# A change to a kernel

A Trainium2 kernel in raw Bass. Each change is traced through the code before it is run; then its result is given, and at the end why.

## The inputs

From the reference program:

~~~python
D_MODEL = 1024
BATCH = 1
SEQ = 1024
DEPTH = 2
DEC_BATCH = 8
DEC_SEQ = 1
PAST_LEN = 4096
PAGE_SIZE = 128
HEAD_DIM = 64
N_RET_HEADS = 4
N_MLSTM_HEADS = 4
N_GDN_HEADS = 4
N_NSA_HEADS = 4
D_RET = N_RET_HEADS * HEAD_DIM
D_MLSTM = N_MLSTM_HEADS * HEAD_DIM
D_GDN = N_GDN_HEADS * HEAD_DIM
D_NSA = N_NSA_HEADS * HEAD_DIM
D_MIX = D_RET + D_MLSTM + D_GDN + D_NSA
CHUNK = 64
GDN_CONV = 4
NSA_KV_ROWS = 6
NSA_CACHE_ROWS = 4
CMP_STRIDE = 16
CMP_LEN = 2 * CMP_STRIDE
SLC_BLOCK = 64
SLC_TOPK = 16
WINDOW = 512
Q_BLOCK = 128
T5_BUCKETS = 32
T5_MAX_DIST = 1024
ROPE_BASE = 10000.0
D_FF = 2816
FFN_CONV = 3
EPS = 1e-6
IN_WIDTHS = (D_RET, D_RET, D_RET, D_RET,
             D_MLSTM, D_MLSTM, D_MLSTM, N_MLSTM_HEADS, N_MLSTM_HEADS, D_MLSTM,
             3 * D_GDN, N_GDN_HEADS, N_GDN_HEADS, D_GDN,
             D_NSA, NSA_KV_ROWS * HEAD_DIM, 3 * N_NSA_HEADS)
D_IN = sum(IN_WIDTHS)
IN_SPLITS = tuple(int(s) for s in np.cumsum(IN_WIDTHS)[:-1])
~~~

The reference program's inputs, by name, type and shape:

~~~text
x_prompt: float32 [1, 1024, 1024]
x_sample: float32 [8, 1, 1024]
cache_nsa_kv: float32 [2, 320, 128, 4, 64]
cache_swa_kv: float32 [2, 8, 512, 2, 64]
state_ret: float32 [2, 8, 4, 64, 64]
state_mlstm_C: float32 [2, 8, 4, 64, 64]
state_mlstm_n: float32 [2, 8, 4, 64]
state_mlstm_m: float32 [2, 8, 4]
state_gdn: float32 [2, 8, 4, 64, 64]
state_gdn_conv: float32 [2, 8, 3, 768]
state_ffn_conv: float32 [2, 8, 2, 2816]
page_table: int32 [8, 32]
rel_bias: float32 [32, 4]
norm_pre_mix: float32 [2, 1024]
w_in: float32 [2, 1024, 3740]
mlstm_b_i: float32 [2, 4]
mlstm_b_f: float32 [2, 4]
gdn_conv_w: float32 [2, 4, 768]
gdn_A_log: float32 [2, 4]
gdn_dt_bias: float32 [2, 4]
nsa_cmp_pe: float32 [2, 32, 2, 64]
nsa_cmp_w: float32 [2, 2, 32, 64, 64]
ret_norm: float32 [2, 256]
mlstm_norm: float32 [2, 256]
gdn_norm: float32 [2, 256]
w_out: float32 [2, 1024, 1024]
norm_post_mix: float32 [2, 1024]
norm_pre_ffn: float32 [2, 1024]
w_ffn_gate: float32 [2, 1024, 2816]
w_ffn_up: float32 [2, 1024, 2816]
ffn_conv_w: float32 [2, 3, 2816]
w_ffn_down: float32 [2, 2816, 1024]
norm_post_ffn: float32 [2, 1024]
~~~

## The kernel

This version passes the check below. Parts that the changes do not touch are left out, as marked.

~~~python
import math
from contextlib import ExitStack
import numpy as np
import concourse.bass as bass
from concourse import mybir
F32 = mybir.dt.float32
F32R = mybir.dt.float32r
I32 = mybir.dt.int32
ALU = mybir.AluOpType
ACT = mybir.ActivationFunctionType
AX = mybir.AxisListType
ds = bass.ds
P = 128
D = 1024
KD = D // P
SEQ = 1024
NB = 8
DEPTH = 2
NT = SEQ // P
TT = NT + 1
TOK = SEQ + NB
ROWS = TT * P
XROWS = ROWS + 3 * P
# ... lines 24 to 29 left out
SEG = TOK // 3
DQ = 256
HD = 64
H = 4
NEG = -1.0e30
EPS = 1e-6
PAST = 4096
PAGES = 32
NPOOL = 320
WIN = 512
# ... lines 40 to 51 left out
class Loads:
    def __init__(self, eng, sem):
        self.eng, self.sem, self.n = eng, sem, 0
    def __call__(self, out, in_, slow=False):
        self.eng.dma_start(out, in_, allow_slow_non_contiguous=slow).then_inc(self.sem, 16)
        self.n += 16
    def all_in(self):
        self.eng.wait_ge(self.sem, self.n)
# ... lines 60 to 67 left out
        return self.sems[name]
    def next_stage(self):
        self.stage_ctx.close()
        self.sems, self.stage_ctx = {}, ExitStack()
    def clear(self, kept=None):
        if kept is not None:
            self.nc.gpsimd.sem_clear(kept)
        self.nc.gpsimd.sem_clear(range(min(self.nums), max(self.nums) + 1))
        self.nc.all_engine_barrier(sem_only=True)
def program(nc, io):
    with ExitStack() as ctx:
        kit = Kit(nc, ctx)
        S = kit.sem
        def sb(c, name, shape, dt=F32):
            return c.enter_context(nc.sbuf_tensor(name, shape, dt))
        ps = ctx.enter_context(nc.psum_tensor("ps", [P, 8, 512], F32))
        ident = sb(ctx, "ident", [P, P])
        mhalf = sb(ctx, "mhalf", [P, 16])
        zrow = sb(ctx, "zrow", [P, 1024])
# ... lines 87 to 93 stand in the diff
        kept = ctx.enter_context(nc.semaphore("kept"))
        page_in = [ctx.enter_context(nc.semaphore(f"page_in{k}")) for k in range(NHALF)]
        tabs = SampleTables(nc, ctx)
        env = dict(locals())
        first_stage(kit, env, io, tabs)
        kit.next_stage()
        with nc.Fori(0, DEPTH) as l:
            with ExitStack() as c:
                h_hi = sb(c, "h_hi", [P, KD, ROWS], F32R)
                h_lo = sb(c, "h_lo", [P, KD, ROWS], F32R)
                project_in(kit, env, io, l, h_hi, h_lo)
            kit.next_stage()
            if io.get("mixers", True):
                mixers(kit, env, io, l)
            with ExitStack() as c:
                h_hi = sb(c, "h2_hi", [P, KD, ROWS], F32R)
                h_lo = sb(c, "h2_lo", [P, KD, ROWS], F32R)
                project_out(kit, env, io, l, h_hi, h_lo)
                kit.next_stage()
# ... lines 113 to 117 left out
        with nc.Block() as b:
            @b.sync
            def _(sp):
                st = Loads(sp, S("st"))
                st(io["y_prompt"][0], x_cur[0:SEQ, :])
                st(io["y_sample"][:, 0, :], x_cur[SEQ:TOK, :])
# ... lines 124 to 126 left out
class NextNorm:
    def __init__(self, nc, ctx, stage, rows):
        def sb(name, shape):
            return ctx.enter_context(nc.sbuf_tensor(f"{stage}_{name}", shape, F32))
# ... lines 131 to 139 left out
def norm_gain(kit, io, N, sp, l):
    sp.dma_start(N.gT[:], io["norm_pre_mix"][ds(l, 1), :].rearrange("a (k p) -> p (a k)", p=P),
                 allow_slow_non_contiguous=True).then_inc(kit.sem("gain_in"), 16)
def norm_store(kit, env, N, sp, t):
    S = kit.sem
    sp.wait_ge(S("h_ready"), t + 1)
    sp.dma_start(env["h_next"][t], N.h[:, t % 2].rearrange("p k n -> p (k n)")).then_inc(S(f"h_stored{t % 2}"), 16)
def norm_stored(kit, sp):
    S = kit.sem
# ... lines 149 to 151 left out
    S, ps = kit.sem, env["ps"]
# ... lines 153 to 159 left out
    S = kit.sem
# ... lines 161 to 165 left out
    S = kit.sem
# ... lines 167 to 169 left out
    S = kit.sem
    dve.wait_ge(S("x_squared"), t + 1)
    kit.nc.vector.tensor_scalar(N.stat(1, t), N.stat(0, t), EPS, None, ALU.add).then_inc(S("x_eps"), 1)
def norm_scale(kit, N, dve, t):
    S = kit.sem
    dve.wait_ge(S("x_rms"), t + 1)
    kit.nc.vector.tensor_scalar(N.row(t), N.xt[:, t], N.stat(2, t), None, ALU.mult).then_inc(S("x_normed"), 1)
def norm_whole(kit, env, N, dve, t):
    S, ps = kit.sem, env["ps"]
    dve.wait_ge(S("x_turned"), t + 1)
    if t >= 2:
        dve.wait_ge(S(f"h_stored{t % 2}"), 16 * (t // 2))
    if t == 0:
        dve.wait_ge(S("gain_in"), 16)
    kit.nc.vector.tensor_tensor(N.h[:, t % 2], ps[:, 6:8, :].rearrange("p a (k n) -> p (a k) n", k=4),
                                N.gT[:].unsqueeze(2).to_broadcast([P, KD, P]), ALU.mult).then_inc(S("h_ready"), 1)
def first_stage(kit, env, io, tabs):
    nc, S, ps, ident, mhalf, zrow = kit.nc, kit.sem, env["ps"], env["ident"], env["mhalf"], env["zrow"]
    x_cur, y_mix, z = env["x_cur"], env["y_mix"], env["z"]
    V = nc.vector
    with ExitStack() as c:
        def sb(name, shape, dt=F32):
# ... lines 192 to 259 stand in the diff
                nc.tensor.matmul(ps[0:1, 4, 160:160 + H], oned[:, SNW:SNW + 1], rel[:], start=True, stop=True)
                nc.tensor.matmul(ps[0:H, 5, 0:256], rel[:], oned[:, SCM:SCM + 256],
                                 start=True, stop=True).then_inc(S("sample_looked_up"), 1)
            @b.gpsimd
            def _(pool):
                nc.gpsimd.iota(part[:], [[0, 1]], base=0, channel_multiplier=1).then_inc(S("numbered"), 1)
                pool.wait_ge(S("zeroed"), 1)
                for t in range(TT):
                    norm_root(kit, env, N, pool, t)
            @b.scalar
            def _(act):
                def square(t):
                    act.wait_ge(S(f"x_in{t}"), 16)
                    if t >= 2:
                        act.wait_ge(S("x_turned"), t - 1)
                    nc.scalar.activation(N.row(t), N.xt[:, t], ACT.Square, scale=1.0 / 32.0, accum_out=N.stat(0, t)).then_inc(S("x_squared"), 1)
                for t in range(TT):
                    square(t)
# ... lines 278 to 291 stand in the diff
                norm_eps(kit, N, dve, 1)
                norm_scale(kit, N, dve, 1)
                dve.wait_ge(S("ident_in"), 16)
                link(V.tensor_copy(tabs.spread[:], ident[0:32, 0:32].unsqueeze(2).to_broadcast([32, 32, 4])))
                for t in range(TT):
# ... lines 297 to 310 stand in the diff
                link(V.tensor_tensor(tabs.rows[:, 0, :], ptab[:], low3[:].to_broadcast([P, 2 * NB]), ALU.add))
                link(V.tensor_scalar(tabs.rows[:, 1, :], tabs.rows[:, 0, :], 8 * NPOOL, None, ALU.add))
                dve.wait_ge(S("sample_looked_up"), 1)
                link(V.tensor_copy(tabs.slc[:].rearrange("p j h -> p (j h)"), ps[:, 4, 0:32 * H]))
                link(V.tensor_copy(tabs.win[:].rearrange("p j h -> p (j h)"), ps[:, 4, 128:128 + 4 * H]))
                link(V.tensor_copy(tabs.new[:], ps[0:1, 4, 160:160 + H]))
                link(V.tensor_copy(tabs.cmp[:], ps[0:H, 5, 0:256]))
        kit.clear()
def project_in(kit, env, io, l, h_hi, h_lo):
    nc, S, ps, z, mhalf = kit.nc, kit.sem, env["ps"], env["z"], env["mhalf"]
    V, A, G_ = nc.vector, nc.scalar, nc.gpsimd
    NBK, NZO = 8, 14
    CHUNKS = (5, 6, 7, 0, 1, 2, 3, 4, 8, 9)
    conv_in = {30 + 7 * j: j for j in range(NT)}
    conv_act = {36 + 7 * j: j for j in range(NT)}
    conv_scale = {38 + 7 * j: j for j in range(NT)}
    def z_wait(eng, n):
        eng.wait_ge(S("z_even") if n % 2 == 0 else S("z_odd"), n // 2 + 1)
    with ExitStack() as c:
        def sb(name, shape, dt=F32):
            return c.enter_context(nc.sbuf_tensor(name, shape, dt))
# ... lines 332 to 338 left out
        cw = sb("zi_cw", [P, 4, 768])
        qkscale = sb("zi_qks", [P, 8])
# ... lines 341 to 344 left out
        def cols(t):
            return slice(t * P, t * P + P)
        with nc.Block(no_gpsimd_drain=True) as b:
            @b.sync
            def _(sp):
                def load_h(t):
                    if t >= 3:
                        sp.wait_ge(S("h_low"), t - 2)
                    sp.dma_start(h[:, t % 3].rearrange("p k n -> p (k n)"), env["h_next"][t]).then_inc(S(f"h_in{t % 3}"), 16)
                def load(i):
                    if i >= 2:
                        sp.wait_ge(S("lo_ready"), KD * (i - 1))
                    a = CHUNKS[i] * ZC
                    sp.dma_start(raw[:, i % 2], io["w_in"][ds(l, 1), :, a:a + ZC]
                                 .rearrange("a (k p) n -> p (a k) n", p=P)).then_inc(S(f"w_in{i % 2}"), 16)
                load_h(0)
                for k in range(0, KD, 2):
                    a = CHUNKS[0] * ZC
                    sp.dma_start(raw[:, 0, k:k + 2], io["w_in"][ds(l, 1), k * P:k * P + 2 * P, a:a + ZC]
# ... lines 364 to 372 stand in the diff
                            sp.wait_ge(S(f"z_stored{k}"), 16 * len(range(k, 3 * TT, NZO)))
                    else:
                        sp.wait_ge(S("x_silu"), j)
                    for k in range(4):
                        r0 = PADROWS + j * P - 3 + k
                        sp.dma_start(zs[:, k], z[r0:r0 + P, GX:GX + 768]).then_inc(S("conv_in"), 16)
                def conv_store(j):
                    sp.wait_ge(S("x_scaled"), j + 1)
                    sp.dma_start(env["g_conv"][j * P:j * P + P, :], conved(j)).then_inc(S(f"x_stored{j % 2}"), 16)
                for i in range(NZ):
                    for t in range(TT):
# ... lines 384 to 389 stand in the diff
                                     zo[:, n % NZO]).then_inc(S(f"z_stored{n % NZO}"), 16)
                        if n - 2 in conv_scale:
                            conv_store(conv_scale[n - 2])
                        if n in conv_in:
                            conv_loads(conv_in[n])
                    if i + 2 < NZ:
                        load(i + 2)
                for k in range(NZO):
                    sp.wait_ge(S(f"z_stored{k}"), 16 * len(range(k, TT * NZ, NZO)))
                for q in range(2):
                    sp.wait_ge(S(f"x_stored{q}"), 16 * (NT // 2))
            @b.tensor
            def _(pe):
                for i in range(NZ):
                    for t in range(TT):
                        n = i * TT + t
                        if i == 0:
                            pe.wait_ge(S("h_low"), t + 1)
# ... lines 408 to 419 left out
            def _(pool):
                link = Link(pool, S("p"))
                pool.wait_ge(S("conv_consts"), 32)
                for j in range(NT):
                    pool.wait_ge(S("conv_in"), 64 * (j + 1))
                    for k in range(4):
                        link(G_.tensor_tensor(zs[:, k], zs[:, k], cw[:, k, :], ALU.mult))
# ... lines 427 to 472 left out
            def _(dve):
# ... lines 474 to 481 left out
                def chunk(i, t):
# ... lines 483 to 499 left out
                    if n in conv_scale:
                        j = conv_scale[n]
                        qk = conved(j)[:, 0:512].rearrange("p (h d) -> p h d", d=HD)
                        dve.wait_ge(S("conv_consts"), 32)
                        dve.wait_ge(S("l2_r"), j + 1)
                        link(V.tensor_tensor(ss8[:, 1], ss8[:, 1], qkscale[:], ALU.mult))
                        link(V.tensor_tensor(qk, qk, bc(ss8[:, 1], 8, [P, 8, HD]), ALU.mult), S("x_scaled"))
# ... lines 507 to 521 left out
def project_out(kit, env, io, l, h_hi, h_lo):
    nc, S, ps, ident, mhalf = kit.nc, kit.sem, env["ps"], env["ident"], env["mhalf"]
    x_cur, y_mix = env["x_cur"], env["y_mix"]
    V, A = nc.vector, nc.scalar
    with ExitStack() as c:
        def sb(name, shape, dt=F32):
            return c.enter_context(nc.sbuf_tensor(name, shape, dt))
# ... lines 529 to 548 left out
        with nc.Block(no_gpsimd_drain=True) as b:
            @b.sync
            def _(sp):
                def load_y(t):
                    if t >= 3:
                        sp.wait_ge(S("y_turned"), t - 2)
                    sp.dma_start(yt[:, t % 3], y_mix[rows(t), :]).then_inc(S(f"y_in{t % 3}"), 16)
                def load_x(t):
                    if t >= 3:
                        sp.wait_ge(S("x_normed"), t - 2)
                        sp.wait_ge(S(f"x_stored{t % 3}"), 16 * (t // 3))
                    sp.dma_start(xt[:, t % 3], x_cur[rows(t), :]).then_inc(S(f"x_in{t % 3}"), 16)
# ... lines 561 to 569 left out
                gains = Loads(sp, S("gains_in"))
                gains(gb[:], io["norm_post_mix"][ds(l, 1), :].rearrange("a n -> (a n)").partition_broadcast(P))
                gains(gT[:], io["norm_pre_ffn"][ds(l, 1), :].rearrange("a (k p) -> p (a k)", p=P), slow=True)
                for k in range(2, KD):
                    load_w(k)
                load_x(0)
                load_y(2)
                load_x(1)
                load_x(2)
                for t in range(TT):
# ... lines 580 to 583 left out
                    if t + 3 < TT:
                        load_x(t + 3)
# ... lines 586 to 667 left out
            def _(dve):
# ... lines 669 to 678 left out
                def residual(t):
# ... lines 680 to 685 left out
                    dve.wait_ge(S(f"x_in{t % 3}"), 16 * (t // 3 + 1))
# ... lines 687 to 721 left out
def ffn_up(kit, env, io, l, h_hi, h_lo):
    nc, S, ps, ident, f_all = kit.nc, kit.sem, env["ps"], env["ident"], env["f_all"]
    with ExitStack() as c:
        def sb(name, shape, dt=F32):
            return c.enter_context(nc.sbuf_tensor(name, shape, dt))
        side = sb("fu_side", [P, NF, 19])
# ... lines 728 to 730 left out
        g = sb("fu_g", [P, 2, 2 + TOK])
        cv = sb("fu_c", [P, 2, TOK])
        fo = sb("fu_f", [P, 4, TOK])
# ... lines 734 to 742 left out
        with nc.Block(no_gpsimd_drain=True) as b:
            @b.sync
            def _(sp):
# ... lines 746 to 752 left out
                ld = Loads(sp, S("ld"))
# ... lines 754 to 761 left out
                st = Loads(sp, S("st"))
                sp.wait_ge(S("rows_ready"), NF)
# ... lines 764 to 771 left out
            def _(pe):
# ... lines 773 to 776 left out
                def last_rows(f):
                    pe.wait_ge(S("gate_read"), 3 * f + 3)
                    if f:
                        pe.wait_ge(S("rows_ready"), f)
                    else:
                        pe.wait_ge(S("side_read"), 1)
                    nc.tensor.transpose(ps[0:10, 7, 0:P], g[:, f % 2, SEQ:SEQ + 10], ident[:]).then_inc(S("rows_turned"), 1)
# ... lines 784 to 799 left out
            def _(act):
# ... lines 801 to 805 left out
                def last_rows(f):
                    act.wait_ge(S("rows_turned"), f + 1)
                    nc.scalar.activation(rows_out[:, f * P:f * P + P], ps[0:10, 7, 0:P], ACT.Copy).then_inc(S("rows_ready"), 1)
# ... lines 809 to 824 left out
            def _(dve):
# ... lines 826 to 833 left out
                for f in range(NF):
# ... lines 835 to 837 left out
                    cw = [side[:, f, r:r + 1] for r in (16, 17, 18)]
                    gf, cp, cs = g[:, f % 2], cv[:, f % 2, 0:SEQ], cv[:, f % 2, SEQ:TOK]
                    dve.wait_ge(S("gate_read"), 3 * f + 3)
                    link(nc.vector.tensor_scalar(cp, gf[:, 0:SEQ], cw[0], None, ALU.mult))
                    link(nc.vector.scalar_tensor_tensor(cp, gf[:, 1:1 + SEQ], cw[1], cp, ALU.mult, ALU.add))
                    link(nc.vector.scalar_tensor_tensor(cp, gf[:, 2:2 + SEQ], cw[2], cp, ALU.mult, ALU.add))
                    link(nc.vector.tensor_scalar(cs, past[:, :, 0], cw[0], None, ALU.mult))
                    link(nc.vector.scalar_tensor_tensor(cs, past[:, :, 1], cw[1], cs, ALU.mult, ALU.add))
                    link(nc.vector.scalar_tensor_tensor(cs, gf[:, 2 + SEQ:2 + TOK], cw[2], cs, ALU.mult, ALU.add), S("conved"))
# ... lines 847 to 855 left out
def ffn_down(kit, env, io, l, N):
    nc, S, ps, mhalf, x_cur, f_all = kit.nc, kit.sem, env["ps"], env["mhalf"], env["x_cur"], env["f_all"]
    V, A = nc.vector, nc.scalar
# ... lines 859 to 868 left out
    with ExitStack() as c:
        def sb(name, shape, dt=F32):
            return c.enter_context(nc.sbuf_tensor(name, shape, dt))
# ... lines 872 to 881 left out
        def width(g):
            a, e = GROUPS[g]
            return min((e - a) * P, TOK - a * P)
        def earlier(g, f):
            return GROUPS[g - 1][0] + f if g and f < GROUPS[g - 1][1] - GROUPS[g - 1][0] else None
        def height(t):
            return min(P, TOK - t * P)
# ... lines 889 to 897 left out
        with nc.Block(no_gpsimd_drain=True) as b:
            @b.sync
            def _(sp):
# ... lines 901 to 903 left out
                other = Loads(sp, S("others"))
                for pp in range(len(GROUPS) * PAIRS):
# ... lines 906 to 913 left out
                    if pp == 4:
                        other(gb[:], io["norm_post_ffn"][ds(l, 1), :].rearrange("a n -> (a n)").partition_broadcast(P))
                        other(xt[:], x_cur[0:ROWS, :].rearrange("(t p) n -> p t n", p=P))
                        norm_gain(kit, io, N, sp, 1 - l)
# ... lines 918 to 920 left out
                    if p in H_STORE_AT and earlier(g, H_STORE_AT[p]) is not None:
                        norm_store(kit, env, N, sp, earlier(g, H_STORE_AT[p]))
                for t in range(*GROUPS[LAST]):
                    store(t)
                    norm_store(kit, env, N, sp, t)
# ... lines 926 to 1055 left out
def bc(ap, n, shape):
    return ap.unsqueeze(2).to_broadcast(shape)
class PromptStates:
    def __init__(self, nc, ctx):
        def sb(name, shape):
            return ctx.enter_context(nc.sbuf_tensor(name, shape, F32))
# ... lines 1062 to 1065 left out
    def store(self, kit, io, l, sp):
        st = Loads(sp, kit.sem("prompt_states"))
        for hp in range(2):
# ... lines 1069 to 1073 left out
            st(io["p_n"][ds(l, 1), 0, hp:H:2].rearrange("a h (d o) -> d (a h) o", o=1),
               self.Caug[d, :, hp * (HD + 1) + HD:hp * (HD + 1) + HD + 1], slow=True)
# ... lines 1076 to 1080 left out
def turn_number(kind, t):
    return 5 * t + 1 + "mgrkx".index(kind)
class PromptTiles:
    def __init__(self, nc, ctx, states):
        def sb(name, *shape):
            return ctx.enter_context(nc.sbuf_tensor("r_" + name, [P, *shape], F32))
# ... lines 1087 to 1118 left out
def prompt_sync(kit, env, io, l, R, sp, beside):
    S, z = kit.sem, env["z"]
    def tiles(a, n):
        return z[PADROWS:PADROWS + SEQ, a:a + n].rearrange("(t p) n -> p t n", p=P)
    def vector(name):
        return io[name][ds(l, 1)].rearrange("a n -> (a n)").partition_broadcast(P)
    def heads_in(t):
# ... lines 1126 to 1132 left out
        ld = Loads(sp, S(f"heads_in{q}"))
# ... lines 1134 to 1136 left out
    def values_in(t):
# ... lines 1138 to 1145 left out
        ld = Loads(sp, S(f"values_in{q}"))
# ... lines 1147 to 1150 left out
    ld = Loads(sp, S("gates_in"))
# ... lines 1152 to 1157 left out
    ldc = Loads(sp, S("tables_in"))
    ldc(R.rope[:], io["c_rope"][0:SEQ].rearrange("(t p) n -> p t n", p=P))
# ... lines 1160 to 1169 left out
    beside(Loads(sp, env["kept"]))
    for t in range(NT + 1):
# ... lines 1172 to 1175 left out
        if t:
            sp.wait_ge(S("y_ready"), t)
            sp.dma_start(env["y_mix"][t * P - P:t * P, 0:768], R.y[:, (t - 1) % 2].rearrange("p a n -> p (a n)")).then_inc(S(f"y_stored{(t - 1) % 2}"), 16)
# ... lines 1179 to 1181 left out
    nc, S, mhalf = kit.nc, kit.sem, env["mhalf"]
    G_ = nc.gpsimd
    link = Link(pool, S("p"))
# ... lines 1185 to 1192 left out
def prompt_tensor(kit, env, R, pe):
    nc, S, ps, ident = kit.nc, kit.sem, env["ps"], env["ident"]
    T = nc.tensor
    def turn(kind, t, parts):
        number = turn_number(kind, t)
# ... lines 1198 to 1360 left out
def prompt_scalar(kit, env, R, act):
    nc, S, ps = kit.nc, kit.sem, env["ps"]
    A = nc.scalar
    link = Link(act, S("a"))
    def evict(kind, t, dst, n):
        act.wait_ge(S("turned"), turn_number(kind, t))
# ... lines 1367 to 1382 left out
    link(A.activation(R.qa[:, AB:AB2 + 1], R.qa[:, AB:AB2 + 1], ACT.Ln, bias=1.0), S("softplus"))
# ... lines 1384 to 1387 left out
    for t in range(-1, NT + 1):
# ... lines 1389 to 1425 left out
        if prep:
            act.wait_ge(S("shifted"), n + 1)
            for h in range(H):
                m = A.activation(R.w2[:, h, :], R.w2[:, h, :], ACT.Exp, bias=R.qa[:, NEGG, n, h:h + 1])
# ... lines 1430 to 1436 left out
        if prep:
            for h in range(H):
                m = A.activation(R.wm[:, h, :], R.wm[:, h, :], ACT.Exp, bias=R.qa[:, CROW, n, h:h + 1])
# ... lines 1440 to 1461 left out
def prompt_vector(kit, env, R, dve):
    nc, S, ps, ident = kit.nc, kit.sem, env["ps"], env["ident"]
    V = nc.vector
    link = Link(dve, S("v"))
    qa = R.qa
    def heads(ap, n=HD):
        return bc(ap, ap.shape[1], [ap.shape[0], ap.shape[1], n])
# ... lines 1469 to 1479 left out
    link(V.tensor_copy(R.pick[:], bc(R.tile[:], NT, [32, NT, P])))
    dve.wait_ge(S("gates_in"), 16 * 7)
    def bias(j):
        return R.gates[:, 4 * j:4 * j + 4].unsqueeze(1).to_broadcast([P, NT, H])
    link(V.tensor_tensor(qa[:, IC], R.zsm[:, 0, :, 0:4], bias(0), ALU.add))
    link(V.tensor_tensor(qa[:, LF], R.zsm[:, 0, :, 4:8], bias(1), ALU.add))
    link(V.tensor_tensor(qa[:, G], R.zsm[:, 1, :, 0:4], bias(2), ALU.add))
# ... lines 1487 to 1496 left out
    link(V.scalar_tensor_tensor(qa[:, G], qa[:, G], -1.0, bias(3), ALU.mult, ALU.mult), S("lf_g"))
# ... lines 1498 to 1509 left out
    link(V.tensor_tensor(R.grow[:], ps[0:32, 1, P:2 * P].unsqueeze(1).to_broadcast([32, H, P]), bc(R.own[:], H, [32, H, P]), ALU.mult))
# ... lines 1511 to 1532 left out
    link(V.scalar_tensor_tensor(R.mrow[:], ps[0:32, 1, 0:P].unsqueeze(1).to_broadcast([32, H, P]), -1.0, bc(R.own[:], H, [32, H, P]), ALU.mult, ALU.mult), S("rows"))
# ... lines 1534 to 1659 left out
    for hp in range(2):
        d = slice(HD * hp, HD * hp + HD)
        link(V.tensor_tensor(R.Sret[d, :, d], R.Sret[d, :, d], bc(R.den[d, 0, hp:H:2], 2, [HD, 2, HD]), ALU.mult))
# ... lines 1663 to 1683 left out
def copy_states(kit, io, z, l, sp):
    st = Loads(sp, kit.sem("states_copied"))
    p0, s0 = PADROWS, PADROWS + SEQ
    st(io["p_nsa"][ds(l, 1), 0].rearrange("a t r d -> (a t) (r d)"), z[p0:p0 + SEQ, NKV:NKV + 256])
    st(io["p_swa"][ds(l, 1), 0].rearrange("a t r d -> (a t) (r d)"), z[p0 + SEQ - WIN:p0 + SEQ, NKV + 256:NKV + 384])
    st(io["p_gconv"][ds(l, 1), 0].rearrange("a r n -> (a r) n"), z[p0 + SEQ - 3:p0 + SEQ, GX:GX + 768])
    st(io["s_nsa"][ds(l, 1), :, 0].rearrange("a b r d -> (a b) (r d)"), z[s0:s0 + NB, NKV:NKV + 256])
    st(io["s_swa"][ds(l, 1), :, WIN - 1].rearrange("a b r d -> (a b) (r d)"), z[s0:s0 + NB, NKV + 256:NKV + 384])
    st(io["s_swa"][ds(l, 1), :, 0:WIN - 1].rearrange("a b t r d -> (a b) (t r d)"),
       io["cache_swa_kv"][ds(l, 1), :, 1:WIN].rearrange("a b t r d -> (a b) (t r d)"))
# ... lines 1694 to 1696 left out
def sample_heads(ld, io, z, dst, a, groups, pitch=256):
    s0 = PADROWS + SEQ
# ... lines 1699 to 1702 left out
class SampleData:
    STATES = ("ret", "mlstm_C", "gdn")
    def __init__(self, nc, ctx):
        def sb(name, shape):
            return ctx.enter_context(nc.sbuf_tensor(name, shape, F32))
# ... lines 1708 to 1712 left out
        self.cw = sb("d_cw", [R, 4, 3, HD])
# ... lines 1714 to 1724 left out
    def load(self, io, z, l, ld):
        rz, mz, mo, taps, cw, gg, sc, par = self.rz, self.mz, self.mo, self.taps, self.cw, self.gg, self.sc, self.par
        gains, rope, nst, mst = self.gains, self.rope, self.nst, self.mst
        R = H * NB
        s0 = PADROWS + SEQ
        sample_heads(ld, io, z, rz, RQ, 4)
        sample_heads(ld, io, z, mz, MQ, 3)
        sample_heads(ld, io, z, mo, MO, 1)
        sample_heads(ld, io, z, taps[:, 3], GX, 3)
        sample_heads(ld, io, z, gg, GG, 1)
        for h in range(H):
            hb = slice(h * NB, h * NB + NB)
            for j, a in enumerate((MI, MF, GA, GB)):
                ld(sc[hb, j:j + 1], z[s0:s0 + NB, a + h:a + h + 1], slow=True)
            for j, name in enumerate(("mlstm_b_i", "mlstm_b_f", "gdn_dt_bias", "gdn_A_log")):
                ld(par[hb, j:j + 1], io[name][ds(l, 1), h:h + 1].rearrange("a n -> (a n)").partition_broadcast(NB))
            for j, name in enumerate(("ret_norm", "mlstm_norm", "gdn_norm")):
                ld(gains[hb, j], io[name][ds(l, 1), h * HD:h * HD + HD].rearrange("a n -> (a n)").partition_broadcast(NB))
            ld(cw[hb].rearrange("p j g n -> p (j g) n"), io["gdn_conv_w"][ds(l, 1)]
               .rearrange("a j (g n) -> (a j g) n", g=3)[:, h * HD:h * HD + HD].partition_broadcast(NB))
            ld(taps[hb, 0:3].rearrange("p j g n -> p (j g) n"), io["state_gdn_conv"][ds(l, 1)]
               .rearrange("a b j (g n) -> (a b) (j g) n", g=3)[:, :, h * HD:h * HD + HD])
            ld(nst[hb], io["state_mlstm_n"][ds(l, 1), :, h].rearrange("a b d -> (a b) d"))
            ld(mst[hb], io["state_mlstm_m"][ds(l, 1), :, h:h + 1].rearrange("a b d -> (a b) d"), slow=True)
        ld(rope[:], io["c_rope"][SEQ:SEQ + 1, :].rearrange("a n -> (a n)").partition_broadcast(R))
        ld(self.scal[:, 0:1], io["c_dec"])
        for j, name in enumerate(self.STATES):
            ld(self.st3[j][:].rearrange("p d e -> p (d e)"), io[f"state_{name}"][ds(l, 1)].rearrange("a b h (q d) e -> (a b h q) (d e)", d=16))
        self.loaded = ld.n
    def store(self, kit, io, y_mix, l, sp):
        st = Loads(sp, kit.sem("sample_states"))
        for h in range(H):
            hb = slice(h * NB, h * NB + NB)
            st(y_mix[SEQ:TOK, 0:768].rearrange("b (j n) -> b j n", j=3)[:, :, h * HD:h * HD + HD], self.y[hb])
            st(io["s_n"][ds(l, 1), :, h].rearrange("a b d -> (a b) d"), self.nst[hb])
            st(io["s_m"][ds(l, 1), :, h:h + 1].rearrange("a b d -> (a b) d"), self.mnew[hb], slow=True)
# ... lines 1761 to 1763 left out
def recurrent_sample(kit, env, io, l, data, pd):
    nc, S, ps, ident, mhalf, kept = kit.nc, kit.sem, env["ps"], env["ident"], env["mhalf"], env["kept"]
    V, A = nc.vector, nc.scalar
    R = H * NB
    rz, mz, mo, taps, cw, gg, sc, par = data.rz, data.mz, data.mo, data.taps, data.cw, data.gg, data.sc, data.par
# ... lines 1769 to 1773 left out
    with ExitStack() as c:
        def sb(name, shape):
            return c.enter_context(nc.sbuf_tensor(name, shape, F32))
# ... lines 1777 to 1795 left out
        def cc(i, n=1):
            return col[:, i:i + n]
        with nc.Block() as b:
# ... lines 1799 to 1837 left out
            def _(act):
# ... lines 1839 to 1846 left out
                link(A.activation(cc(E1, 2), cc(E1, 2), ACT.Ln, bias=1.0), S("softplus"))
# ... lines 1848 to 1856 left out
            def _(dve):
# ... lines 1858 to 1873 left out
                link(V.tensor_tensor(taps[:], taps[:], cw[:], ALU.mult))
# ... lines 1875 to 1966 left out
TL = 1152
WL = 768
TWC = TL + WL
class PromptData:
    def __init__(self, nc, ctx, wb, peadd):
        def sb(name, shape):
            return ctx.enter_context(nc.sbuf_tensor(name, shape, F32))
        self.nc, self.wb, self.peadd = nc, wb, peadd
        self.kT = sb("p_kT", [P, SEQ])
        self.qT = sb("p_qT", [P, H, SEQ])
# ... lines 1977 to 1980 left out
        self.T = sb("p_T", [P, H, SEQ])
        self.TW = sb("p_TW", [P, H, WIN + P])
        self.valid = sb("p_valid", [P, NT])
    def scratch(self, ctx):
        def sb(name, shape):
            return ctx.enter_context(self.nc.sbuf_tensor(name, shape, F32))
        self.zq = sb("p_zq", [P, NT, 320])
        self.cT = sb("p_cT", [P, SEQ + 32])
        self.pe_in = sb("cw_pe", [32, P])
CW, CC = SEQ, SEQ + 640
NC = SEQ // 16 - 1
def prompt_loads(kit, env, io, l, pd, sp):
    S, z = kit.sem, env["z"]
    zr = z[PADROWS:PADROWS + SEQ, :]
    ld = Loads(sp, S("p_ld"))
    ld(pd.zk[:], zr[:, NKV:NKV + 384].rearrange("(t p) n -> p t n", p=P))
    pin = Loads(sp, S("pe_in"))
    pin(pd.pe_in[:], io["nsa_cmp_pe"][ds(l, 1)].rearrange("a j c d -> (a j) (c d)"))
    sp.wait_ge(S("wb_zero"), 1)
    lw = Loads(sp, S("wb_in"))
    for cc in range(2):
        lw(pd.wb[cc * HD:cc * HD + HD, :, cc * HD:cc * HD + HD], io["nsa_cmp_w"][ds(l, 1), cc].rearrange("a j d e -> d (a j) e"))
    ldq = Loads(sp, S("q_ld"))
    ldq(pd.zq[:, :, 0:256], zr[:, NQ:NQ + 256].rearrange("(t p) n -> p t n", p=P))
    ldq(pd.zq[:, :, 256:320], zr[:, NQ:NQ + HD].rearrange("(t p) n -> p t n", p=P))
    ld2 = Loads(sp, S("p_ld2"))
# ... lines 2007 to 2015 stand in the diff
    nc, S, ps, ident = kit.nc, kit.sem, env["ps"], env["ident"]
    pe.wait_ge(S("p_ld"), 16)
    g = 0
    for kind in range(3 + H):
        for half in range(2):
            if g == 6:
                pe.wait_ge(S("pe_in"), 16)
                nc.tensor.transpose(ps[:, 5, 0:32], pd.pe_in[:], ident[0:32, 0:32]).then_inc(S("pe_turned"), 1)
            if g in between:
                between[g]()
            if g >= 3:
                pe.wait_ge(S("p_read"), g - 2)
            for i in range(4):
                t = 4 * half + i
                if kind == 0:
                    m = nc.tensor.transpose(ps[:, g % 3, i * P:i * P + P], pd.zk[:, t, 0:P], ident[:])
                else:
                    if kind == 3 and i == 0:
                        pe.wait_ge(S("q_ld"), 32)
                    src = pd.zk[:, t, HD:HD + P] if kind == 1 else pd.zk[:, t, 256:256 + P] if kind == 2 else \
                        pd.zq[:, t, (kind - 3) * HD:(kind - 1) * HD]
# ... lines 2037 to 2049 left out
def prompt_turns_act(kit, env, pd, act):
    nc, S, ps = kit.nc, kit.sem, env["ps"]
    g = 0
    for kind in range(3 + H):
        for half in range(2):
            cols = slice(512 * half, 512 * half + 512)
            part = slice(HD, P) if kind == 1 else slice(0, HD) if kind == 2 else slice(0, P)
            dst = pd.cT[:, cols] if kind == 0 else pd.kT[part, cols] if kind <= 2 else pd.qT[:, kind - 3, cols]
            if g == 6:
                act.wait_ge(S("pe_turned"), 1)
                nc.scalar.activation(pd.cT[:, SEQ:SEQ + 32], ps[:, 5, 0:32], ACT.Copy).then_inc(S("peT"), 1)
            act.wait_ge(S("p_turned"), g + 1)
            nc.scalar.activation(dst, ps[part, g % 3, :], ACT.Copy, scale=0.125 if kind >= 3 else 1.0).then_inc(S("p_read"), 1)
# ... lines 2063 to 2066 left out
    nc, S, ps = kit.nc, kit.sem, env["ps"]
    V = nc.vector
# ... lines 2069 to 2074 left out
    S, ps = kit.sem, env["ps"]
    V = kit.nc.vector
# ... lines 2077 to 2080 left out
def nsa_prompt(kit, env, io, l, pd, data, states):
    nc, S, ps, ident, y_mix = kit.nc, kit.sem, env["ps"], env["ident"], env["y_mix"]
    V, A = nc.vector, nc.scalar
    kT, qT, kc, vc, zk, ng, T, TW, valid = pd.kT, pd.qT, pd.kc, pd.vc, pd.zk, pd.ng, pd.T, pd.TW, pd.valid
    WT = WIN // P
# ... lines 2086 to 2111 left out
    with ExitStack() as c:
        def sb(name, shape):
            return c.enter_context(nc.sbuf_tensor(name, shape, F32))
# ... lines 2115 to 2124 left out
        with nc.Block(no_gpsimd_drain=True) as b:
            @b.tensor
            def _(pe):
# ... lines 2128 to 2154 left out
                def values(k, j):
                    bl = blocks(k)
                    for i in unit(k, j):
                        g = first[k] + i
                        col, n, v, kind, start, stop = bl[i]
                        taken(pe, g)
                        dst = ps[0:HD, 7, :] if kind == "c" else ps[0:HD, 6, :] if kind == "s" else ps[HD:P, 6, :]
# ... lines 2162 to 2193 left out
            def _(dve):
                link = Link(dve, S("v"))
                def take(k, h, branches):
# ... lines 2197 to 2204 left out
                    for br in branches:
                        if br == "s":
                            link(V.tensor_tensor_reduce(row[:, 0:nk], flat[:, 0:nk], T[:, h, SEQ - nk:SEQ], 1.0, -3.0e38, ALU.add, ALU.max, mk[:, 1:2]))
                        elif br == "w":
                            link(V.tensor_tensor_reduce(row[:, CW:CW + nw], flat[:, 1024:1024 + nw], TW[:, h, WIN + P - nw:WIN + P], 1.0, -3.0e38, ALU.add, ALU.max, mk[:, 2:3]))
# ... lines 2210 to 2264 left out
            def _(act):
                def exps(k, h):
                    t, nk, w0, nw, ncm = span(k)
                    act.wait_ge(S("maxed"), 4 * k + h + 1)
                    for br, (a, n) in enumerate(((CC, ncm), (0, nk), (CW, nw))):
                        m = A.activation(s[:, k % 2, h, a:a + n], s[:, k % 2, h, a:a + n], ACT.Exp, bias=neg[:, k % 2, h, br:br + 1],
# ... lines 2271 to 2298 left out
            def _(sp):
                stored = (data.store(kit, io, env["y_mix"], l, sp), states.store(kit, io, l, sp), copy_states(kit, io, env["z"], l, sp))
                for k, t in enumerate(ORDER):
                    sp.wait_ge(S("y_ready"), k + 1)
                    sp.dma_start(y_mix[t * P:t * P + P, 768:1024], y[:, k % 2].rearrange("p h d -> p (h d)")).then_inc(S(f"y_stored{k % 2}"), 16)
# ... lines 2304 to 2308 left out
SL, SCM, SWN, SNW = 0, PAST, PAST + 256, PAST + 256 + WIN
# ... lines 2310 to 2313 left out
class SampleTables:
    def __init__(self, nc, ctx):
        def sb(name, shape, dt=F32):
            return ctx.enter_context(nc.sbuf_tensor(name, shape, dt))
# ... lines 2318 to 2324 left out
def nsa_sample(kit, env, io, l):
    nc, S, ps, ident, tabs = kit.nc, kit.sem, env["ps"], env["ident"], env["tabs"]
    z, y_mix, page_in = env["z"], env["y_mix"], env["page_in"]
    V, A, G_ = nc.vector, nc.scalar, nc.gpsimd
    s0 = PADROWS + SEQ
    MS = 72
    QTR = 4
    with ExitStack() as c:
        def sb(name, shape, dt=F32):
            return c.enter_context(nc.sbuf_tensor(name, shape, dt))
# ... lines 2335 to 2364 left out
        st = sb("e_st", [H * NB, 8])
# ... lines 2366 to 2384 left out
        with nc.Block() as b:
            @b.sync
            def _(sp):
                ld = Loads(sp, S("ld"))
# ... lines 2389 to 2394 left out
                ldw = Loads(sp, S("win_in"))
                ldw(win, io["cache_swa_kv"][ds(l, 1)].rearrange("a b (n j) r d -> n (a b) (j r d)", j=4))
                ldn = Loads(sp, S("new_in"))
                ldn(ng[:], z[s0:s0 + NB, NG:NG + 12].rearrange("b (h r) -> h b r", h=H), slow=True)
# ... lines 2399 to 2404 left out
                so = Loads(sp, S("st"))
                so(y_mix[SEQ:TOK, 768:1024].rearrange("b (h d) -> h b d", h=H), y[:])
                so.all_in()
            @b.gpsimd
            def _(pool):
# ... lines 2410 to 2412 left out
                def load(u):
                    if u >= NHALF:
                        pool.wait_ge(S("s_pv"), (u - NHALF) // 2 + 1)
                    G_.indirect_dma_start(
                        half_batch(u // 2, u % 2).rearrange("p j n -> p (j n)"), None, table,
                        bass.IndirectOffsetOnAxis(ap=idx[:, u:u + 1], axis=0)).then_inc(page_in[u % NHALF], 16)
# ... lines 2419 to 2427 left out
                load(0)
                load(1)
                pool.wait_ge(S("ld"), 16 * 6)
                for u in range(2, NHALF - 2):
                    load(u)
# ... lines 2433 to 2435 left out
                load(NHALF - 2)
                load(NHALF - 1)
                for m in range(2, NB):
                    stage(2 * m)
                    stage(2 * m + 1)
                    for u in (2 * m + 3, 2 * m + 4):
                        if u < 2 * NB:
                            load(u)
# ... lines 2444 to 2632 left out
            def _(act):
# ... lines 2634 to 2645 left out
                def cmp_exp(bb):
                    act.wait_ge(S("c_max"), bb + 1)
                    A.activation(scm[:], scm[:], ACT.Exp, bias=st[0:H, 1:2], accum_out=st[0:H, 2:3]).then_inc(S("c_exp"), 1)
# ... lines 2649 to 2840 left out
def mixers(kit, env, io, l):
    with ExitStack() as c:
        data = SampleData(kit.nc, c)
        states = PromptStates(kit.nc, c)
        recurrent_prompt(kit, env, io, l, states, lambda ld: data.load(io, env["z"], l, ld))
# ... lines 2846 to 2848 left out
        pd = PromptData(kit.nc, c, wb, peadd)
# ... lines 2850 to 2855 left out
OUTS = [("y_prompt", (1, SEQ, D)), ("y_sample", (NB, 1, D)),
        ("p_nsa", (2, 1, SEQ, 4, HD)), ("p_swa", (2, 1, WIN, 2, HD)), ("p_ret", (2, 1, 4, HD, HD)),
        ("p_C", (2, 1, 4, HD, HD)), ("p_n", (2, 1, 4, HD)), ("p_m", (2, 1, 4)), ("p_gdn", (2, 1, 4, HD, HD)),
        ("p_gconv", (2, 1, 3, 768)), ("p_ffn_conv", (2, 1, 2, DFF)),
        ("s_nsa", (2, NB, 1, 4, HD)), ("s_swa", (2, NB, WIN, 2, HD)), ("s_ret", (2, NB, 4, HD, HD)),
# ... lines 2861 to 2871 left out
def constants():
# ... lines 2873 to 2875 left out
    pos = np.concatenate([np.arange(SEQ), [PAST]]).astype(f)
# ... lines 2877 to 2890 left out
    d1, d2 = 1023 - np.arange(TL), 639 - np.arange(WL)
    return {
# ... lines 2893 to 2897 left out
        "c_onehot": np.concatenate([onehot(d1, d1 >= 0), onehot(d2, (d2 >= 0) & (d2 < WIN))], 1),
        "c_onehot_dec": np.concatenate([onehot(x, ok) for x, ok in (
            (PAST - np.arange(PAST), np.arange(PAST) >= 0),
            (PAST - (16 * np.arange(256) + 31), np.arange(256) < 255),
            (WIN - np.arange(WIN), np.arange(WIN) > 0),
# ... lines 2903 to 2905 left out
        "c_qkscale": np.broadcast_to(np.repeat(np.array([0.0625, 0.5], f), H), (P, 8)).copy(),
        "c_valid": (np.arange(SEQ) >= 31).astype(f).reshape(NT, P).T.copy(),
# ... lines 2908 to 2914 left out
def kernel(**inputs):
# ... lines 2916 to 2918 left out
    arrays, io = {}, {}
    for name, a in {**inputs, **constants()}.items():
        arrays[name] = np.ascontiguousarray(a)
        io[name] = nc.dram_tensor(name, a.shape, mybir.dt.from_np(np.asarray(a).dtype), kind="ExternalInput").ap()
    for name, shape in OUTS:
        io[name] = nc.dram_tensor(name, shape, F32, kind="ExternalOutput").ap()
# ... lines 2925 to 2927 left out
~~~

## The check

Each version is built for the chip and then run in the instruction-level simulator with its race detector on. The run must end, and the outputs must be finite and agree with the reference within bounds. A version can fail by a data race, a semaphore race, a deadlock, NaN or inf, wrong values, a read of memory that it has not written, or a refusal by the build. The simulator fills memory that was never written with NaN and refuses most reads of bytes that still belong to an earlier tile.

## Change 1, to the kernel above

~~~diff
--- before.py
+++ after.py
@@ -87,7 +87,7 @@
         x_cur = nc.dram_tensor("x_cur", (XROWS, D), F32, kind="Internal").ap()
         z = nc.dram_tensor("z", (PADROWS + ROWS, DIN), F32, kind="Internal").ap()
         y_mix = nc.dram_tensor("y_mix", (XROWS, D), F32, kind="Internal").ap()
-        wdist = nc.dram_tensor("wdist", (H, P, TWC), F32, kind="Internal").ap()
+        wdist = nc.dram_tensor("wdist", (H, TWC), F32, kind="Internal").ap()
         h_next = nc.dram_tensor("h_next", (TT, P, D), F32, kind="Internal").ap()
         g_conv = nc.dram_tensor("g_conv", (SEQ, 768), F32, kind="Internal").ap()
         f_all = nc.dram_tensor("f_all", (NF, P, TOK), F32, kind="Internal").ap()
@@ -192,68 +192,65 @@
             return c.enter_context(nc.sbuf_tensor(name, shape, dt))
         N = NextNorm(nc, c, "st", 2)
         rel = sb("b_rel", [33, H])
-        relb = sb("b_relb", [33, H, P])
         oneh = sb("b_oneh", [33, TWC])
-        rows_sb = sb("b_rows", [P, H, TWC])
+        rows_sb = sb("b_rows", [H, TWC])
         oned = sb("t_oneh", [33, NDEC])
         ptab = sb("t_ptab", [P, 2 * NB], I32)
         part = sb("t_part", [P, 1], I32)
         low3 = sb("t_low3", [P, 1], I32)
-        BIAS_AFTER = {1: 0, 3: 1, 5: 2, 7: 3}
         with nc.Block() as b:
             @b.sync
             def _(sp):
                 sp.dma_start(ident[:], io["c_ident"]).then_inc(S("ident_in"), 16)
-                for t in range(NT):
+                def load_x(t):
                     sp.dma_start(N.xt[:, t], io["x_prompt"][0, t * P:t * P + P, :]).then_inc(S(f"x_in{t}"), 16)
-                    if t == 1:
-                        norm_gain(kit, io, N, sp, 0)
-                    if t == 2:
-                        ld = Loads(sp, S("ld"))
-                        ld(rel[0:32, :], io["rel_bias"])
-                        ld(oneh[:], io["c_onehot"])
+                load_x(0)
+                load_x(1)
+                norm_gain(kit, io, N, sp, 0)
+                ld = Loads(sp, S("ld"))
+                ld(rel[0:32, :], io["rel_bias"])
+                ld(oneh[:], io["c_onehot"])
+                ld(oned[:], io["c_onehot_dec"])
+                load_x(2)
+                load_x(3)
+                load_x(4)
                 sp.wait_ge(S("padded"), 1)
                 sp.dma_start(N.xt[0:NB, NT], io["x_sample"][:, 0, :]).then_inc(S(f"x_in{NT}"), 16)
-                ldt = Loads(sp, S("ldt"))
-                ldt(oned[:], io["c_onehot_dec"])
-                for g in range(16):
-                    ldt(ptab[8 * g:8 * g + 8, :], io["page_table"].rearrange("b (t g) -> g (b t)", g=16)[g]
-                        .partition_broadcast(8), slow=True)
                 st = Loads(sp, S("st"))
                 for t in range(TT):
-                    sp.wait_ge(S(f"x_in{t}"), 16)
+                    norm_store(kit, env, N, sp, t)
+                    if t + 5 < NT:
+                        load_x(t + 5)
+                    if t == 0:
+                        ldt = Loads(sp, S("ldt"))
+                        for g in range(16):
+                            ldt(ptab[8 * g:8 * g + 8, :], io["page_table"].rearrange("b (t g) -> g (b t)", g=16)[g]
+                                .partition_broadcast(8), slow=True)
+                for t in range(TT):
                     st(x_cur[rows(t), :], N.xt[:, t])
-                    norm_store(kit, env, N, sp, t)
                 sp.wait_ge(S("zeroed"), 1)
-                for r in range(TOK, XROWS, P):
-                    st(y_mix[r:min(r + P, XROWS), :], zrow[0:min(P, XROWS - r), :])
+                st(y_mix[TOK:ROWS, :], zrow[0:ROWS - TOK, :])
                 for c in range(0, DIN, 1024):
                     n = min(1024, DIN - c)
                     st(z[0:PADROWS, c:c + n], zrow[0:PADROWS, 0:n])
-                sp.wait_ge(S("rows_ready"), H)
-                st(env["wdist"].rearrange("h p n -> p h n"), rows_sb[:])
+                sp.wait_ge(S("rows_ready"), 1)
+                st(env["wdist"], rows_sb[:])
                 norm_stored(kit, sp)
                 st.all_in()
             @b.tensor
             def _(pe):
-                def bias(h):
-                    if h == 0:
-                        pe.wait_ge(S("rel_ready"), 1)
-                    else:
-                        pe.wait_ge(S("rows_ready"), h)
-                    for a in range(4):
-                        m = nc.tensor.matmul(ps[:, a, 0:TWC // 4], relb[:, h, :], oneh[:, a * (TWC // 4):(a + 1) * (TWC // 4)],
-                                             start=True, stop=True)
-                    m.then_inc(S("looked_up"), 1)
+                pe.wait_ge(S("rel_ready"), 1)
+                pe.wait_ge(S("ld"), 48)
+                for a in range(4):
+                    m = nc.tensor.matmul(ps[0:H, a, 0:TWC // 4], rel[:], oneh[:, a * (TWC // 4):(a + 1) * (TWC // 4)], start=True, stop=True)
+                m.then_inc(S("looked_up"), 1)
                 pe.wait_ge(S("ident_in"), 16)
                 for t in range(TT):
                     norm_turn(kit, env, N, pe, t)
-                    if t in BIAS_AFTER:
-                        bias(BIAS_AFTER[t])
-                pe.wait_ge(S("ldt"), 16 * 17)
-                for j in range(32):
-                    a = SL + (j // 16) * 2048 + j % 16
-                    nc.tensor.matmul(ps[:, 4, j * H:j * H + H], oned[:, a:a + 16 * 127 + 1:16], rel[:], start=True, stop=True)
+                    if t < 8:
+                        for j in range(4 * t, 4 * t + 4):
+                            a = SL + (j // 16) * 2048 + j % 16
+                            nc.tensor.matmul(ps[:, 4, j * H:j * H + H], oned[:, a:a + 16 * 127 + 1:16], rel[:], start=True, stop=True)
                 for j in range(4):
                     a = SWN + j
                     nc.tensor.matmul(ps[:, 4, 128 + j * H:128 + j * H + H], oned[:, a:a + 4 * 127 + 1:4], rel[:], start=True, stop=True)
@@ -278,14 +275,10 @@
             @b.vector
             def _(dve):
                 link = Link(dve, S("v"))
-                def bias_rows(h):
-                    dve.wait_ge(S("looked_up"), h + 1)
-                    link(V.tensor_copy(rows_sb[:, h, :].rearrange("p (a n) -> p a n", a=4), ps[:, 0:4, 0:TWC // 4]), S("rows_ready"))
                 link(V.memset(N.xt[:, NT], 0.0), S("padded"))
                 link(V.memset(zrow[:], 0.0))
                 link(V.memset(mhalf[:], -0.5), S("zeroed"))
-                link(V.memset(relb[:], 1.0))
-                link(V.memset(rel[32:33, :], 1.0))
+                link(V.memset(rel[32:33, :], 1.0), S("rel_ready"))
                 link(V.memset(tabs.ones[:], 1.0))
                 norm_eps(kit, N, dve, 0)
                 norm_scale(kit, N, dve, 0)
@@ -297,14 +290,12 @@
                     norm_whole(kit, env, N, dve, t)
                     if t + 2 < TT:
                         norm_eps(kit, N, dve, t + 2)
-                    if t == 0:
-                        dve.wait_ge(S("ld"), 32)
-                        link(V.tensor_copy(relb[0:32], bc(rel[0:32, :], H, [32, H, P])), S("rel_ready"))
                     if t + 2 < TT:
                         norm_scale(kit, N, dve, t + 2)
-                    if t - 1 in BIAS_AFTER:
-                        bias_rows(BIAS_AFTER[t - 1])
-                dve.wait_ge(S("ldt"), 16 * 17)
+                    if t == 1:
+                        dve.wait_ge(S("looked_up"), 1)
+                        link(V.tensor_copy(rows_sb[:].rearrange("p (a n) -> p a n", a=4), ps[0:H, 0:4, 0:TWC // 4]), S("rows_ready"))
+                dve.wait_ge(S("ldt"), 16 * 16)
                 dve.wait_ge(S("numbered"), 1)
                 link(V.tensor_scalar(low3[:], part[:], 7, None, ALU.bitwise_and))
                 link(V.tensor_scalar(ptab[:], ptab[:], 8, None, ALU.mult))
@@ -364,9 +355,9 @@
                                  .rearrange("a (k p) n -> p (a k) n", p=P)).then_inc(S(f"w_first{k // 2}"), 16)
                 load_h(1)
                 load_h(2)
-                load(1)
-                sp.dma_start(cw[:].rearrange("p a n -> p (a n)"), io["gdn_conv_w"][ds(l, 1)].rearrange("a j n -> (a j n)").partition_broadcast(P)).then_inc(S("conv_consts"), 16)
-                sp.dma_start(qkscale[:], io["c_qkscale"]).then_inc(S("conv_consts"), 16)
+                def conv_consts():
+                    sp.dma_start(cw[:].rearrange("p a n -> p (a n)"), io["gdn_conv_w"][ds(l, 1)].rearrange("a j n -> (a j n)").partition_broadcast(P)).then_inc(S("conv_consts"), 16)
+                    sp.dma_start(qkscale[:], io["c_qkscale"]).then_inc(S("conv_consts"), 16)
                 def conv_loads(j):
                     if j == 0:
                         for k in range(NZO):
@@ -384,6 +375,10 @@
                         n = i * TT + t
                         if i == 0 and t + 3 < TT:
                             load_h(t + 3)
+                        if n == 2:
+                            load(1)
+                        if n == 5:
+                            conv_consts()
                         z_wait(sp, n)
                         a = CHUNKS[i] * ZC
                         sp.dma_start(z[PADROWS + t * P:PADROWS + t * P + P, a:a + ZC],
@@ -2007,9 +2002,9 @@
     ld2(pd.ng[:].rearrange("p t h b -> p t (h b)"), zr[:, NG:NG + 12].rearrange("(t p) n -> p t n", p=P))
     wt = env["wdist"].tensor
     for h in range(H):
-        base = h * P * TWC + P - 1
-        ld2(pd.T[:, h, :], bass.AP(wt, base, [[TWC - 1, P], [1, SEQ]]))
-        ld2(pd.TW[:, h, :], bass.AP(wt, base + TL, [[TWC - 1, P], [1, WIN + P]]))
+        base = h * TWC + P - 1
+        ld2(pd.T[:, h, :], bass.AP(wt, base, [[-1, P], [1, SEQ]]))
+        ld2(pd.TW[:, h, :], bass.AP(wt, base + TL, [[-1, P], [1, WIN + P]]))
     ld2(pd.valid[:], io["c_valid"])
     return (ld, ldq, pin, lw, ld2)
 def prompt_turns_pe(kit, env, pd, pe, between):
~~~

### Trace

1. The hunks in order.
 - `wdist` shrinks from (H, P, TWC) to (H, TWC).
 - `first_stage` drops `relb`, and `rows_sb` becomes [H, TWC]. SP's load order changes. `oned` moves from `ldt` to `ld`. `x_cur` stores lose their `x_in` waits. The `y_mix` zeroing becomes rows TOK to ROWS.
 - PE does the `wdist` lookup once, in banks 0-3, partitions 0:4. It spreads the bank 4 lookups over the norm tiles.
 - DVE raises `rel_ready` on the memset of `rel[32:33]`, copies the rows once at t == 1, and waits `ldt` for 256.
 - `project_in` moves `load(1)` to n == 2 and the constant loads to n == 5.
 - `prompt_loads` reads `wdist` with partition step -1.

2. Are the lookup operands complete? `ld` now carries three DMAs: `rel[0:32]`, `oneh`, `oned`. That is 48, and PE waits `ld` for 48, the full sum, so intermediate engine counts cannot satisfy it. Row 32 of `rel` comes from `V.memset(rel[32:33, :], 1.0)` with `rel_ready`, and PE waits for 1. All 33 rows are written. The old `relb` held 1.0 in row 32 and `rel` broadcast above it, so each of its P output rows was the row now computed once per head.

3. Shapes: `rel[:]` [33, 4] against `oneh` [33, 480] gives [4, 480] in `ps[0:H, a, 0:480]`, inside one bank. Four of them give TWC = 1920. DVE copies `ps[0:H, 0:4, 0:480]` to `rows_sb` [4, 1920], all starting at partition 0. `looked_up` sits on the fourth matmul; the Trainium skill's TensorE page states that matmuls complete in program order, so one increment covers the four.

4. Can PE and DVE collide on a bank? After `looked_up`, PE does not write banks 0-3 in the printed code. DVE reads 0-3 once, and `norm_whole` reads 6:8. The bank 4 writes moved among the turns: t = 0 does j 0..3, t = 7 does j 28..31, 32 in all, with columns up to 127. Column 128 on is still written after the loop. DVE reads bank 4 only after `sample_looked_up`, on a later matmul. Each lookup is `start=True, stop=True` with no accumulation across them, so clearing the bank's bits loses nothing. The printed code does not show the body of `norm_turn`, but the old bias lookups sat among the same turns in banks 0-3, and bank 4 holds only the lookups.

5. Does SP's reordered loading starve the norm pipeline? SP issues x 0..4 and the sample tile, then after `norm_store(t)` issues x t+5 for t = 0, 1, 2, giving 5, 6, 7. All nine tiles are loaded.
 - First trip: `norm_store(0)` needs `h_ready` 1. Of SP's loads this needs `gain_in`, `ident_in`, x 0, x 1 and the three under `ld`, all issued earlier.
 - Middle: DVE's trip t = 3 needs x 5 for `norm_eps(5)`. SP issues x 5 after `h_ready` 1, reached at DVE's t = 0.
 - DVE's t = 5 needs x 7, issued after `h_ready` 3, reached at t = 2.
 - Last: `norm_eps(8)` at t = 6 needs the sample tile, issued after `padded`, DVE's first instruction.
 DVE's new `looked_up` wait at t == 1 depends on PE's instructions before its turns, which need only `ld` and the memset. `norm_whole(t)` waits for `h_stored` of t - 2; SP reaches that store after `h_ready` t - 1. No cycle.

6. Is `st(x_cur[rows(t), :], N.xt[:, t])` ordered after the load without its own wait? SP has passed `h_ready` 9 before any of these stores. ACT's `square(t)` waits `x_in{t}` 16, raises `x_squared`, DVE takes it in `norm_eps`, and through `x_rms`, `norm_scale`, PE's turn and `norm_whole` it reaches `h_ready`. The chain exists for each t, the late loads 5, 6 and 7 included. Nothing printed rewrites `N.xt`; `norm_scale` writes `N.row(t)`. Ordered.

7. `ldt` carries 16 page-table DMAs, 16 × 16 = 256, matching DVE's `16 * 16`. PE no longer reads anything under `ldt`, since `oned` is in `ld`. `rows_ready` rises once and SP waits for 1. `zeroed` is still waited before `zrow` is stored.

8. Does the smaller `y_mix` zeroing leave a read uncovered? ROWS = 1152, TOK = 1032, XROWS = 1536. Rows 1032..1151 take 120 rows of `zrow`. Rows 1152..1535 are now never written. `project_out` loads `y_mix[rows(t), :]` for t below TT = 9, ending at 1152 with tiles of P rows. `x_cur` beyond 1152 was never filled by `first_stage` either. The body of `rows` is left out; no printed reader goes past ROWS.

9. New `wdist` reads. Old address: h·P·TWC + 127 + p(TWC-1) + n, meaning row p, column 127 - p + n. New: h·TWC + 127 - p + n, the same column of the one row.
 - T: column from 0 (p = 127, n = 0) to 127 + 1023 = 1150, below TL = 1152.
 - TW: 1152 + 0 to 1152 + 127 + 639 = 1918, below 1920. For h = 3 the top is 5760 + 1918 = 7678 of 7680.
 The last dim stays contiguous. Overlapping source rows are legal, since the Trainium skill's DMA page says that a source may repeat. The negative step is on the DRAM side, where the skill states no sign restriction, and SBUF's partition dim remains ordinary. The Trainium skill does not say how a builder treats it, so a residual doubt stays. The store finishes by `st.all_in()` and the barrier in `kit.clear()` before these reads.

10. `project_in`: `load(1)` goes out before `z_wait(sp, 2)`, after z tiles 0 and 1 are ready. It has no `lo_ready` wait, as i < 2. `w_in1` still rises before `load(3)`. A consumer needing raw chunk 1 before finishing z tile 1 would hang SP. PE needs chunk 1 only at n = 9; the splitting of chunk 1 into its low part is in DVE and other lines left out, so its timing cannot be placed. `load(2)` waits `lo_ready` 8 after tile 8, by when `load(1)` has been issued.

11. `conv_consts()` at n = 5 raises 32 in total. The pool waits 32 before its first `conv_in`, whose loads begin at n = 30, and DVE's printed wait comes at n = 38. The pool lines before that wait show no printed z work. The later issue therefore holds nothing at tiles 0..5. Only this definition and call issue the loads, once per layer.

12. Weighing: counts, banks, bounds and the removed waits all close. The riskiest new access is the step of -1 over `wdist`; its addresses stay between 0 and 7678 and match the old columns. The remaining exposures are a refusal of that step and a hang from `load(1)` at n = 2, and neither is shown by a printed line. The forecast is a pass.

Verdict before the run: it passes the check (chance of passing: 80 in 100).

### Result

The version was refused by the build.

~~~text
ValueError: I-7871: neuron-cc cannot compile the DMA traced at kernel.py:56. Its source access pattern on wdist is [[-1, 128], [1, 1024]] ([step, count] in elements, after Bass reshaped it to match the other side), starting at element 127. Dim 0 has a step of -1, and only a later dim may step backwards through DRAM. Issue one DMA for each step of dim 0, or copy in forward order and reorder afterwards (a matmul with a flipped identity reverses the partitions of finite values).
  line 2921, in kernel: r = run_bass_kernel_spmd(nc, [arrays], core_ids=[0])
~~~

## Trying a fix

The message refuses the first skewed read in `prompt_loads`: the source on `wdist` has dim 0 `[-1, 128]`, dim 1 `[1, 1024]`, start 127, which is `base` for h = 0 with `pd.T`. DRAM may be stepped backwards only in a later dim. Partition p must read column 127 - p + n, so with one row per head dim 0 must fall by 1. The old layout had P equal rows, and moving one row down and one column left gave TWC - 1 = 1919. The `[[-1, P], ...]` lines set it off; the `pd.TW` line has the same slip. A repair needs P equal rows in DRAM. One store can repeat the small `rows_sb` P times, keeping the single lookup. Reversing the row instead would make n step backwards, element by element.

~~~diff
--- before.py
+++ after.py
@@ -88,5 +88,5 @@
         z = nc.dram_tensor("z", (PADROWS + ROWS, DIN), F32, kind="Internal").ap()
         y_mix = nc.dram_tensor("y_mix", (XROWS, D), F32, kind="Internal").ap()
-        wdist = nc.dram_tensor("wdist", (H, TWC), F32, kind="Internal").ap()
+        wdist = nc.dram_tensor("wdist", (H, P, TWC), F32, kind="Internal").ap()
         h_next = nc.dram_tensor("h_next", (TT, P, D), F32, kind="Internal").ap()
         g_conv = nc.dram_tensor("g_conv", (SEQ, 768), F32, kind="Internal").ap()
@@ -235,5 +235,5 @@
                     st(z[0:PADROWS, c:c + n], zrow[0:PADROWS, 0:n])
                 sp.wait_ge(S("rows_ready"), 1)
-                st(env["wdist"], rows_sb[:])
+                st(env["wdist"], rows_sb[:].unsqueeze(1).to_broadcast([H, P, TWC]))
                 norm_stored(kit, sp)
                 st.all_in()
@@ -2003,7 +2003,7 @@
     wt = env["wdist"].tensor
     for h in range(H):
-        base = h * TWC + P - 1
-        ld2(pd.T[:, h, :], bass.AP(wt, base, [[-1, P], [1, SEQ]]))
-        ld2(pd.TW[:, h, :], bass.AP(wt, base + TL, [[-1, P], [1, WIN + P]]))
+        base = h * P * TWC + P - 1
+        ld2(pd.T[:, h, :], bass.AP(wt, base, [[TWC - 1, P], [1, SEQ]]))
+        ld2(pd.TW[:, h, :], bass.AP(wt, base + TL, [[TWC - 1, P], [1, WIN + P]]))
     ld2(pd.valid[:], io["c_valid"])
     return (ld, ldq, pin, lw, ld2)
~~~

Both reads get back the step of 1919 and the bounds of the passing version, and the store writes every row they touch. It stays one DMA on `st`, so the counts hold. The source keeps its H partitions in dim 0 and repeats by a step of 0 in the middle, which a source may do. New risk lies in how the build takes that repeat. The refusal may also have hidden a hang from `load(1)` at n == 2, whose consumers are left out. Chance of passing: 82 in 100.

The patched version deadlocked.

~~~text
DeadlockException: Deadlock detected!
simulate(): machine quiescent with 64 timeline(s) still parked — deadlock:
  core 0 I-3147: parked on SemWait { wait: SyncWait { sync_type: semaphore, id: 154, ant_name: Some("conv_consts"), wait_mode: sem_ge_imm, wait_value: Some(32), wait_reg: None }, receive_overhead_ns: 8 }
  core 0 I-3308: parked on SemWait { wait: SyncWait { sync_type: semaphore, id: 150, ant_name: Some("w_in1"), wait_mode: sem_ge_imm, wait_value: Some(16), wait_reg: None }, receive_overhead_ns: 8 }
  core 0 I-3310: parked on DeviceAcquire { device: Engine { engine: Activation, component: WAIT_STAGE }, role: OTHER, parts: DeviceParts { mask: 65535, mode: 0 } }
  core 0 I-3311: parked on DeviceAcquire { device: Engine { engine: Activation, component: WAIT_STAGE }, role: OTHER, parts: DeviceParts { mask: 65535, mode: 0 } }
[cut]
~~~

### A second try, on top of the first

The first fault is gone: the build accepts the repeated store and the 1919 steps. A second fault that it hid now shows, in `project_in`. Activation is parked on `w_in1` for 16, which only `load(1)` raises; another timeline, likely the pool, waits on `conv_consts` for 32. The list is cut. SP issues `load(1)` at n == 2, after `z_wait` for n = 0 and n = 1. Activation likely splits chunk 1 before it finishes what one of those z tiles needs, so each waits for the other, and SP never reaches `conv_consts()` at n == 5. The moved `load(1)` set it off. It must precede every z wait, so it returns behind `load_h(2)`. The constants can stay late: the pool's multiplications need `conv_in`, first loaded at n == 30.

~~~diff
--- before.py
+++ after.py
@@ -356,4 +356,5 @@
                 load_h(1)
                 load_h(2)
+                load(1)
                 def conv_consts():
                     sp.dma_start(cw[:].rearrange("p a n -> p (a n)"), io["gdn_conv_w"][ds(l, 1)].rearrange("a j n -> (a j n)").partition_broadcast(P)).then_inc(S("conv_consts"), 16)
@@ -376,6 +377,4 @@
                         if i == 0 and t + 3 < TT:
                             load_h(t + 3)
-                        if n == 2:
-                            load(1)
                         if n == 5:
                             conv_consts()
~~~

SP now issues `load(1)` before its first z wait and before the `h_low` wait of `load_h(3)`, as in the passing version, so `w_in1` reaches 16 with nothing owed to Activation. SP can then pass n == 5 and raise `conv_consts` to 32. The count of loads on `w_in1` is unchanged. What remains is a left-out reader of the constants before tile 5, or wrong values from the bias tables; the printed waits make both unlikely. Chance of passing: 88 in 100.

The patched version passed the check.

The run confirms both repairs together in the simulator; it was not made on a chip. The patch cures the refusal and the deadlock. It gives up the one-row `wdist` in DRAM and the late `load(1)`, and keeps the single lookup, the small `rows_sb` and the late `conv_consts()`. That Activation splits chunk 1 before finishing an early z tile remains a guess at left-out lines; the run shows only that the earlier issue suffices. The message does not name the engine of the wait on `w_in1`, and every odd-numbered `load` raises `w_in1`; `load(1)` is the one that brings it to 16 first. Nor does the run show that `load(1)` must precede every z wait. The first try was also too strict in saying that a repair needs P equal rows in DRAM: the message offers one DMA for each step of dim 0, or a forward copy that is reordered afterwards.

## Why change 1 failed

The rule that decides the refusal comes from the message: in a DRAM access pattern of a DMA, dim 0 may not step backwards, as it did here by -1; only a later dim may. Before the change, P identical rows per head protected these reads: 127 + 1919p + n = 1920p + (127 - p) + n, so the same columns were reached by a forward step.

The deadlock has its own rule: a load that SP issues must not stand behind an SP wait for work that itself needs the load. `load(1)` stood in front of the loop, ahead of every `z_wait`, and that place protected it.

On a chip. The build refuses this version, so no program exists and nothing reaches a chip.

The trace in hindsight. Step 9 found the right access, then wrote "The negative step is on the DRAM side, where the skill states no sign restriction". It kept a residual doubt, and step 12 named a refusal as a remaining exposure but forecast a pass. A missing restriction was weighed as permission, and bounds plus equality of columns as nearly enough for a legal operand.

The printed code held a warning: the old kernel spent a (H, P, TWC) tensor and a large store on P identical rows, whose only printed readers used step `TWC - 1`. Such copies ask for a reason before a change removes them. The -1 in the leading dim of eight DMAs was plain.

Step 10 named the hang that fits the second run's wait on `w_in1`: a consumer needing chunk 1 before an early z tile. It could not place the consumer from the printed lines, and "PE needs chunk 1 only at n = 9" spoke for one reader only. Step 12 let that open question pass as well. The move was a hazard to be settled by a line or avoided.

Step 9's address arithmetic recounts correctly, as do the totals of 48 in step 2 and 256 in step 7.

To carry over. When a change replaces replicated rows in DRAM by one row, check the sign of every step in the DMA pattern that reads it: a backward step in dim 0 on the DRAM side is refused by the build even when every address is in bounds. When a load moves behind a wait on the same queue, find its first consumer and check that the awaited work does not need it.
